# A change to a kernel

A Trainium2 kernel in raw Bass. Each change is traced through the code before it is run; then its result is given, and at the end why.

## The inputs

From the reference program:

~~~python
D_MODEL = 1024
BATCH = 1
SEQ = 256
DEPTH = 1
GRID_W = 64
CTX_LEN = 256
HEAD_DIM = 64
ATTN_HEADS = 8
ATTN_KV_HEADS = 2
GQA_GROUP = ATTN_HEADS // ATTN_KV_HEADS
RET_HEADS = 8
ATTN_WIDTH = ATTN_HEADS * HEAD_DIM
KV_WIDTH = ATTN_KV_HEADS * HEAD_DIM
RET_WIDTH = RET_HEADS * HEAD_DIM
MIX_WIDTH = ATTN_WIDTH + RET_WIDTH
IN_PROJ_WIDTH = ATTN_WIDTH + 2 * KV_WIDTH + 4 * RET_WIDTH
SPLITS = (ATTN_WIDTH, ATTN_WIDTH + KV_WIDTH, ATTN_WIDTH + 2 * KV_WIDTH,
          ATTN_WIDTH + 2 * KV_WIDTH + RET_WIDTH, ATTN_WIDTH + 2 * KV_WIDTH + 2 * RET_WIDTH,
          ATTN_WIDTH + 2 * KV_WIDTH + 3 * RET_WIDTH)
FFN_HIDDEN = -(-8 * D_MODEL // (3 * 256)) * 256
N_MOD = 6
QBLOCK = 128
RET_CHUNK = 128
ROPE_BASE = 10000.0
ATTN_SCALE = HEAD_DIM ** -0.5
EPS = 1e-6
D_MIX = D_MODEL
HGRN_W = D_MIX // 2
CONV_W = D_MIX - HGRN_W
HGRN_HEADS = 4
HGRN_DV = HGRN_W // HGRN_HEADS
HGRN_DK = 128
HGRN_F = HGRN_HEADS * HGRN_DK
CONV_GROUPS = 8
CONV_K = 3
CHUNK = 64
def setup_inputs(seed=0):
    out = dict(first_inputs(seed))
    for name, value in second_inputs(seed + 1).items():
        if name != "x":
            out[name + "_2"] = value
    return out
def setup_inputs(seed=0):
    import zlib
    import numpy as np
    out = dict(_drawn_inputs(seed))
    spreads = {}
    factors = {'g_post_mix': 2.733,
     'g_post_ffn': 2.841,
     'q_norm_g': 8.0,
     'k_norm_g': 8.0,
     'ffn1_norm_2': 5.902,
     'mix_norm_2': 2.919,
     'lb_param_2': 8.0,
     'hgrn_out_norm_2': 8.0,
     'xattn_norm_2': 8.0,
     'mem_norm_2': 8.0,
     'ffn2_norm_2': 24.046,
     'final_norm_2': 8.085}
    for name, (base, spread) in spreads.items():
        noise = np.random.default_rng([zlib.crc32(name.encode()), seed]).standard_normal(out[name].shape)
        drawn = base * np.exp(spread * noise) if base else spread * noise
        out[name] = __import__('jax').numpy.asarray(drawn.astype(out[name].dtype))
    for name, factor in factors.items():
        out[name] = (out[name] * factor).astype(out[name].dtype)
    return out
~~~

## The kernel

This version passes the check below. Parts that the changes do not touch are left out, as marked.

~~~python
from contextlib import ExitStack
import math
import numpy as np
import concourse.bass as bass
from concourse import mybir
F32 = mybir.dt.float32
F32R = mybir.dt.float32r
I32 = mybir.dt.int32
ALU = mybir.AluOpType
ACT = mybir.ActivationFunctionType
AX = mybir.AxisListType
P = 128
T = 256
TB = T // P
D = 1024
KC = D // P
HD = 64
HEADS = 8
# ... lines 19 to 25 left out
MEM_HD = D // MEM_HEADS
EPS = 1e-6
# ... lines 28 to 36 stand in the diff
W_V[1] = W_DN[0] + UP
# ... lines 38 to 44 left out
W_DN[2] = W_UP[2] + 2 * UP
# ... lines 46 to 64 stand in the diff
    mods = []
# ... lines 66 to 79 stand in the diff
_at = 0
# ... lines 81 to 85 left out
N_COLS = _at
# ... lines 87 to 95 left out
    ident = np.eye(P, dtype=np.float32)
    fixed = np.concatenate([ident, np.ones((P, P), np.float32)], axis=1)
# ... lines 98 to 102 left out
    rows = lambda a: np.broadcast_to(a, (P, a.shape[-1]))
    ctx_dist = np.stack([T - 1 - i, T - 1 - (i + P), i, i + P], axis=1)
    inv = (10000.0 ** (-np.arange(HD // 4, dtype=np.float32) / (HD // 4))).astype(np.float32)
    row, col = np.floor(t / 64), t % 64
# ... lines 107 to 112 left out
    src, dst = np.arange(P)[:, None], np.arange(P)[None, :]
# ... lines 114 to 128 left out
    def streamed(self, name, bank):
        self.of[name] = (bank, self.fills[bank], None)
        self.fills[bank] += 1
    def signalled(self, name, bank):
        self.of[name] = (bank, self.fills[bank], self.signals[bank])
        self.fills[bank] += 1
        self.signals[bank] += 1
FIRST_T = [(stage, q) for stage in ("xT", "ctxT") for q in range(4)]
def plan_banks():
    plan = BankPlan()
# ... lines 139 to 147 left out
        for tb in range(TB):
            for half in range(2):
                plan.streamed(("down", f, tb, half), tb * 2 + half)
    def four_transposes(stage, banks=(4, 5, 6, 7)):
        for q, b in enumerate(banks):
            plan.signalled((stage, q), b)
# ... lines 154 to 159 stand in the diff
    plan.signalled(("modT", 0), 7)
    for tile in range(4):
        plan.streamed(("kr", tile), tile)
# ... lines 163 to 170 stand in the diff
    plan.streamed(("mod_row", 2), 7)
    for tb in range(TB):
# ... lines 173 to 176 left out
    for tb in range(TB):
        plan.streamed(("qr", tb), 1 + tb)
    plan.signalled(("kaT", 0), 0)
    for tb in range(TB):
# ... lines 181 to 183 left out
    for q in range(2):
# ... lines 185 to 194 stand in the diff
    plan.streamed(("ret", 1), 2)
# ... lines 196 to 198 left out
        for tb in range(TB):
# ... lines 200 to 213 left out
        for tb, bank in enumerate(banks):
# ... lines 215 to 236 left out
        for tb in range(TB):
# ... lines 238 to 240 left out
        for tb in range(TB):
# ... lines 242 to 246 left out
    for half in range(2):
        for tb in range(TB):
# ... lines 249 to 251 left out
        for tb in range(TB):
# ... lines 253 to 256 left out
def two_blocks_kernel(nc, io):
    plan = plan_banks()
    sems = ExitStack()
    stack = ExitStack()
    named = {}
    def sem(name):
        if name not in named:
            named[name] = sems.enter_context(nc.semaphore(name))
        return named[name]
    with sems, stack:
# ... lines 267 to 276 stand in the diff
        hT_hi = sb("hT_hi", [P, KC, T], F32R)
        hT_lo = sb("hT_lo", [P, KC, T], F32R)
        xn = sb("xn", [P, TB, D])
        gain_row = lambda g, c: memV[:, c, g * 512:(g + 1) * 512]
        over = ExitStack()
# ... lines 282 to 290 stand in the diff
        fixed = sb("fixed", [P, 2 * P])
        cols = sb("cols", [P, N_COLS])
# ... lines 293 to 301 left out
        mod = sb("mod", [P, 48, 2])
# ... lines 303 to 306 left out
        ident = fixed[:, 0:P]
        ones = fixed[:, P:2 * P]
        def col(name, a=0, b=None):
            lo, hi = COLS[name]
            return cols[:, lo + a:(lo + b if b is not None else hi)]
# ... lines 312 to 325 left out
        def carve(start, *shape):
            n = int(np.prod(shape))
            assert start + n <= ARENA, (start, n)
            v = arena[:, start:start + n]
            if len(shape) == 2:
                return v.rearrange("p (a b) -> p a b", b=shape[1])
            if len(shape) == 3:
                return v.rearrange("p (a b c) -> p a b c", b=shape[1], c=shape[2])
            return v
        at = 4096
# ... lines 336 to 342 stand in the diff
        staged = carve(at, 4, 512)
# ... lines 344 to 357 stand in the diff
        ka_all = carve(at, 4, P); at += 512
# ... lines 359 to 368 left out
        row_inv = sb("row_inv", [P, 16])
# ... lines 370 to 374 left out
        at = 2048 + (LEVELS + 2) * P
# ... lines 376 to 396 left out
        bank = [stack.enter_context(nc.psum_tensor(f"bank{b}", [P, 512], F32)) for b in range(8)]
        bank_full = [sem(f"bank{b}_full") for b in range(8)]
# ... lines 399 to 406 stand in the diff
        def free(eng, name):
            b, k, _ = plan.of[name]
            if k:
                eng.wait_ge(bank_read[b], k)
            return bank[b]
        def filled(eng, name):
            b, _, s = plan.of[name]
            eng.wait_ge(bank_full[b], s + 1)
            return bank[b]
        def read_out(eng, name):
            b, k, _ = plan.of[name]
            eng.wait_ge(bank_read[b], k + 1)
        def bank_of(name):
            return bank[plan.of[name][0]]
# ... lines 421 to 434 left out
        def product_done(eng, name, c):
# ... lines 436 to 441 left out
            eng.wait_ge(split_used, unit + 1)
        def x_added(name, tb):
            return lambda eng: [read_out(eng, (*name, tb, c)) for c in range(2)]
        shift_buf = lambda k: shifted_T[:, k % 2, :].rearrange("p (a t) -> p a t", t=T)
# ... lines 446 to 469 stand in the diff
                sp.dma_start(raw[:, u % RING, :], io["weights"][u]).then_inc(raw_ready[u % RING], 16)
# ... lines 471 to 477 left out
            for tb in range(TB):
                sp.wait_ge(sem("out_ready"), tb + 1)
                sp.dma_start(io["out"][tb], xn[:, tb, :]).then_inc(sem("stored"), 16)
            sp.wait_ge(sem("stored"), 16 * TB)
        @block.scalar
        def _(act):
            def high_part(v_slot, u_slot, loads, used, waits=True):
# ... lines 485 to 492 stand in the diff
                while split[0] < min(n, N_W):
                    v = split[0]
                    u = RAW_AT[("w", v)]
                    high_part(v % RING, u % RING, 16 * (u // RING + 1), v - RING + 1, v >= RING)
                    split[0] += 1
            def used(v):
                act.wait_ge(split_used, v + 1)
# ... lines 500 to 505 left out
            def norm_stats(src, ready):
                ready(act)
                n = norms[0]
                norms[0] += 1
                if n:
                    act.wait_ge(sem("norm_rstd"), n)
                act.activation(squares_out[0], src[:, 0, :], ACT.Square, accum_out=ssq[:, 0:1]).then_inc(sem("norm_ss_a"), 1)
                act.wait_ge(sem("norm_ss_a"), n + 1)
# ... lines 514 to 520 stand in the diff
                for q in qs or range(n):
                    if shifted:
                        act.wait_ge(sem("full_T"), shifts[0] + 1)
                        act.activation(hi[:, 2 * q:2 * q + 2, :], shift_buf(shifts[0]), ACT.Copy).then_inc(sem("T_hi"), 1)
# ... lines 525 to 529 left out
                            .then_inc(sem("T_hi"), 1)
# ... lines 531 to 533 left out
                            .then_inc(sem("T_hi"), 1)
            shifts = [0]
            def copy_out(name, dst, func=ACT.Copy, n=512, scale=1.0):
                act.activation(dst, bank_of(name)[:, 0:n], func, scale=scale).then_inc(read_sem(name), 1)
# ... lines 538 to 543 left out
            act.wait_ge(sem("cols_loaded"), 16)
# ... lines 545 to 558 stand in the diff
            split_T(None, shifted=True, hi=hcT_hi, qs=[2, 3])
            act.wait_ge(sem("lg_neg"), 2)
            act.wait_ge(sem("const1_loaded"), 16)
            for fb in range(2):
                for jb in range(TB):
# ... lines 564 to 571 stand in the diff
                    b = filled(act, (name, q))
                    act.activation(dst[:, 2 * q:2 * q + 2, :].rearrange("p a t -> p (a t)"), b[:, :], ACT.Copy)\
                        .then_inc(read_sem((name, q)), 1)
            used(W_IN + 1)
# ... lines 576 to 582 stand in the diff
                copy_out(("vr", tile), vr[:, tile, :])
# ... lines 584 to 614 left out
# ... lines 615 to 621 stand in the diff
            for tb in range(TB):
# ... lines 623 to 631 stand in the diff
# ... lines 632 to 637 left out
            def query_decays(r):
# ... lines 639 to 641 left out
# ... lines 642 to 668 stand in the diff
# ... lines 669 to 673 left out
            for tb in range(TB):
                act.activation(hT_hi[:, 0:4, tb * P:(tb + 1) * P], bank_of(("att", tb))[:, :].rearrange("p (a t) -> p a t", t=P),
                               ACT.Copy).then_inc(sem("T_hi"), 1)
            for r in range(2, HEADS):
# ... lines 678 to 689 stand in the diff
            for tb in range(TB):
                act.wait_ge(sem("ret_centred"), tb + 1)
                act.activation(probs[:, tb, :], xn[:, tb, 512:1024], ACT.Square).then_inc(sem("ret_sq"), 1)
# ... lines 693 to 903 left out
        def _(dve):
            chained = [0]
            def chain(ins):
                chained[0] += 1
# ... lines 908 to 914 stand in the diff
                ins = dve.tensor_tensor(w_lo[:, v_slot, n], raw[:, u_slot, n], w_hi[:, v_slot, n].bitcast(F32), ALU.subtract)
                if last:
                    ins.then_inc(split_ready, 1)
            def low_to(n):
                while lows[0] < min(n, N_W):
                    v = lows[0]
                    low_part(v % RING, RAW_AT[("w", v)] % RING, v + 1)
                    lows[0] += 1
# ... lines 923 to 926 left out
            def norm_stats(src, ready):
                ready(dve)
                n = norms[0]
                norms[0] += 1
                dve.tensor_tensor_reduce(out=squares_out[0], in0=src[:, 1, :], in1=src[:, 1, :], scale=1.0, scalar=0.0,
                                         op0=ALU.mult, op1=ALU.add, accum_out=ssq[:, 1:2]).then_inc(sem("norm_ss_v"), 1)
                dve.wait_ge(sem("norm_rms"), n + 1)
                dve.reciprocal(rstd[:, :], rms[:, :]).then_inc(sem("norm_rstd"), 1)
                dve.wait_ge(sem("norm_rstd"), n + 1)
            def norm_scale(src, dst):
                dve.tensor_scalar(dst[:, 1, :], src[:, 1, :], rstd[:, 1:2], None, ALU.mult).then_inc(sem("xn_v"), 1)
# ... lines 938 to 956 left out
                    dve.wait_ge(sem("T_hi"), hi_seen[0])
# ... lines 958 to 973 left out
                    dve.wait_ge(sem("T_hi"), hi_seen[0])
# ... lines 975 to 1003 left out
            dve.wait_ge(sem("cols_loaded"), 16)
# ... lines 1005 to 1007 left out
            def mod_columns(g):
                b = filled(dve, ("modT", g))
                dve.tensor_tensor(mod[:, 16 * g:16 * g + 16, :].rearrange("p (j b) c -> p j b c", b=4),
                                  b[:, :].rearrange("p (b j r) -> p j b r", b=4, j=4)[:, :, :, 0:2],
# ... lines 1012 to 1019 stand in the diff
            sides = {"xT": ((a_mix[:, :, 0], mod[:, 0:8, 0]), hT_hi, hT_lo), "ctxT": ((a_mix[:, :, 1], mod[:, 0:8, 1]), hcT_hi, hcT_lo)}
            for n in range(4):
                shifted_T_parts([(name, *sides[name[0]]) for name in FIRST_T[2 * n:2 * n + 2]])
                if n < 3:
# ... lines 1024 to 1030 stand in the diff
                g = col("qk_gain", base, base + HD)
# ... lines 1032 to 1035 left out
                dve.tensor_tensor(sn[:, :, 0:half], sin_t[:, :, 0:half], over_heads(g[:, half:HD], TB, half), ALU.mult)
# ... lines 1037 to 1044 stand in the diff
                other = slice(64 * (1 - e), 64 * (1 - e) + 64)
# ... lines 1046 to 1053 left out
            for fb in range(2):
                for jb in range(TB):
                    ins = dve.tensor_tensor(heads(k_fb[:, fb, jb, :]), heads(staged[:, 2 + jb, :]),
# ... lines 1057 to 1063 stand in the diff
            sq = rope_a.rearrange("p (a b) -> p a b", b=P)
            chain(dve.tensor_tensor(sq, kava[:, :, 0:P], kava[:, :, 0:P], ALU.mult))
            dve.reduce_sum(head_ss[:, 0:8], rope_a.rearrange("p (h d) -> p h d", d=HD), AX.X).then_inc(sem("ka_ss"), 1)
# ... lines 1067 to 1116 left out
            def negative_max(s, name, n, scale):
                b = filled(dve, name)
                chain(dve.reduce_max(row_max[:, s:s + 1], b[:, 0:n], AX.X))
                dve.tensor_scalar(row_max[:, s:s + 1], row_max[:, s:s + 1], -scale, None, ALU.mult).then_inc(sem("neg_max"), 1)
# ... lines 1121 to 1127 stand in the diff
                filled(dve, ("krT", 1))
                for tb in range(TB):
# ... lines 1130 to 1142 stand in the diff
                    mod_columns(2)
# ... lines 1144 to 1154 left out
            for r in range(HEADS):
# ... lines 1156 to 1172 left out
                                                   op0=ALU.mult, op1=ALU.mult)
# ... lines 1174 to 1181 stand in the diff
                        dve.wait_ge(sem("T_hi"), hi_seen[0])
# ... lines 1183 to 1189 stand in the diff
                chain(dve.reduce_sum(row_max[:, tb * 8:tb * 8 + 8], heads(b[:, :]), AX.X))
# ... lines 1191 to 1438 left out
        def _(pe):
            def three(out, hi, lo, rhi, rlo, start, stop):
                pe.matmul(out, hi, rhi, start=start, stop=False)
                pe.matmul(out, hi, rlo, start=False, stop=False)
                return pe.matmul(out, lo, rhi, start=False, stop=stop)
# ... lines 1444 to 1455 left out
            def project(v, names, tiles=None, halves=(0, 1), ready=None):
                tiles = tiles or [(hT_hi, hT_lo, 0), (hT_hi, hT_lo, 1)]
                for n, half in enumerate(halves):
                    if ready:
                        ready(half)
                    if n == 0:
                        outs = [free(pe, name) for name in names]
                    unit(v + n, v + n + 1, [(*t, o) for t, o in zip(tiles, outs)], range(4 * half, 4 * half + 4), 512,
                         n == 0, n == 1)
# ... lines 1465 to 1467 left out
            def transpose_input(stage, src):
                scaled[0] += 1
                pe.wait_ge(sem("xn_a"), scaled[0])
                pe.wait_ge(sem("xn_v"), scaled[0])
                transposes(stage, src)
# ... lines 1473 to 1479 left out
            def transposes(stage, src, n=4, qs=None):
                for q in qs or range(n):
# ... lines 1482 to 1486 left out
                    ins.then_inc(full_sem((stage, q)), 1)
            def mod_unit(m):
# ... lines 1489 to 1495 stand in the diff
                    w = raw[:, u % RING, :]
                b = free(pe, ("mod_row", g)) if k == 0 else bank_of(("mod_row", g))
                for j in range(4):
                    ins = pe.matmul(b[32 * j:32 * j + 32, :], silu_c[:, k, :], w[:, 512 * j:512 * j + 512],
                                    start=(k == 0), stop=(k == MOD_K - 1))
                ins.then_inc(mod_used, 1)
# ... lines 1502 to 1507 left out
            def first_transposes(names):
                for stage, q in names:
                    b = free(pe, (stage, q))
# ... lines 1511 to 1531 stand in the diff
                    read_out(pe, (stage, 2 * half + e))
            def first_unit(stage, v, half, tiles, outs, after_high=None):
# ... lines 1534 to 1540 stand in the diff
# ... lines 1541 to 1552 left out
# ... lines 1553 to 1560 stand in the diff
# ... lines 1561 to 1587 left out
            for part, units, tiles in [("vr", 2, both), ("kava", 1, both), ("qa", 2, both[:2]), ("qr", 2, both[:2]),
                                       ("gr", 2, both[:2])]:
                for e in range(units):
                    if e == 0:
                        outs = [free(pe, (part, t)) for t in range(len(tiles))]
# ... lines 1593 to 1600 stand in the diff
# ... lines 1601 to 1609 left out
                    if j < 10:
# ... lines 1611 to 1629 stand in the diff
                    pe.wait_ge(split_ready, v + 1)
                    outs = [(free(pe, ("memV", c, tb)) if half == 0 else bank_of(("memV", c, tb))) for tb in range(TB)]
                    for tb in range(TB):
                        t = slice(tb * P, (tb + 1) * P)
                        for e in range(4):
# ... lines 1635 to 1638 left out
# ... lines 1639 to 1648 stand in the diff
# ... lines 1649 to 1651 left out
            def scores(s):
                h, tb = s // 2, s % 2
                j, kv = h % GROUP, h // GROUP
                b = free(pe, ("scores", s))
                pe.matmul(b[:, :], qaT[:, j, tb * P:(tb + 1) * P], kaT[:, kv, :],
                          start=True, stop=True).then_inc(full_sem(("scores", s)), 1)
# ... lines 1658 to 1668 left out
            def retained(r):
# ... lines 1670 to 1672 left out
                for ib in range(TB):
# ... lines 1674 to 1677 left out
                    for fb in range(2):
# ... lines 1679 to 1706 stand in the diff
# ... lines 1707 to 1717 left out
# ... lines 1718 to 1724 stand in the diff
# ... lines 1725 to 1743 left out
            def ffn(f, stage):
# ... lines 1745 to 1774 left out
                def down(k):
# ... lines 1776 to 1789 left out
                    ins.then_inc(split_used, 1)
                down(0)
# ... lines 1792 to 1800 stand in the diff
# ... lines 1801 to 1980 left out
def lay_out(a):
    f = lambda name: np.asarray(a[name])
    halves = lambda w: [w[512 * h:512 * h + 512].reshape(4, P, -1).transpose(1, 0, 2).reshape(P, UNIT) for h in range(2)]
    whole = lambda w: w.reshape(KC, P, 256).transpose(1, 0, 2).reshape(P, UNIT)
    def project(w, halves_order=(0, 1)):
        return [halves(w[:, c:c + 512])[h] for c in range(0, w.shape[1], 512) for h in halves_order]
# ... lines 1987 to 1991 left out
# ... lines 1992 to 2000 stand in the diff
# ... lines 2001 to 2005 left out
    for at in (512, 0, 1024, 2560, 3072, 2048, 1536):
# ... lines 2007 to 2011 left out
    mods = [f("w_mod")[0][k * P:(k + 1) * P, g * UNIT:(g + 1) * UNIT] for g in range(N_MOD // MOD_K) for k in range(MOD_K)]
    units = {"w": w, "mod": mods}
    col = lambda v: v.reshape(-1, P).T
# ... lines 2015 to 2027 left out
# ... lines 2028 to 2034 stand in the diff
# ... lines 2035 to 2043 left out
    io = {name[3:]: nc.dram_tensor(name, v.shape, mybir.dt.from_np(v.dtype), kind="ExternalInput").ap()
          for name, v in arrays.items()}
# ... lines 2046 to 2050 left out
~~~

## The check

Each version is built for the chip and then run in the instruction-level simulator with its race detector on. The run must end, and the outputs must be finite and agree with the reference within bounds. A version can fail by a data race, a semaphore race, a deadlock, NaN or inf, wrong values, a read of memory that it has not written, or a refusal by the build. The simulator fills memory that was never written with NaN and refuses most reads of bytes that still belong to an earlier tile. The race detector takes semaphore waits and drains, with what follows from them, as order. Queue order serves between TensorE's matmuls and transposes, except in the row-tile case below; on another engine it does not order a compute instruction's write after an earlier compute instruction's read, whatever the distance. It also counts as data races, when nothing orders them, two engines on one PSUM bank and 32-partition quadrant, reads included; two matmuls from different row tiles of one tiling mode into one bank and quadrant; and two Pool instructions in which different Q7 cores both read or both write the same 16 partitions, the cores being counted from each operand's start partition. A wait on an engine's compute instruction covers its earlier compute instructions. Most reads of SBUF or PSUM bytes last written under another tensor's name are refused, padding included.

## Change 1, to the kernel above

~~~diff
--- before.py
+++ after.py
@@ -28,9 +28,9 @@
 UNIT = 2048
 RING = 3
 LEVELS = 7
-W_IN = 0
-W_KV = W_IN + 11
-W_OUT = W_KV + 4
+W_K = 0
+W_IN = W_K + 4
+W_OUT = W_IN + 11
 W_V = [W_OUT + 4, 0]
 W_UP = [W_V[0] + 2, 0, 0]
 W_DN = [W_UP[0] + 2 * UP, 0, 0]
@@ -46,19 +46,25 @@
 N_W = W_DN[2] + UP
 N_MOD = 24
 MOD_K = 8
-STREAM = [("w", W_IN), ("w", W_IN + 1)]
+STREAM = [("w", v) for v in range(W_IN + 2)]
+OWN_MODS = {}
 MODS_BEHIND = {W_IN + 2: 2, W_IN + 3: 2, W_IN + 4: 2, W_IN + 5: 2, W_IN + 7: 1, W_IN + 8: 1, W_IN + 9: 1, W_IN + 10: 1,
-               W_KV: 2, W_KV + 1: 2}
-W_REG = W_OUT + RING + 1
+               W_OUT: 2, W_OUT + 1: 2}
+W_REG = W_OUT + 2
+while (N_W - W_REG) % RING:
+    W_REG += 1
 _m = MOD_K
 for _v in range(W_IN + 2, W_REG):
     STREAM.append(("w", _v))
     for _ in range(MODS_BEHIND.get(_v, 0)):
-        STREAM.append(("mod", _m))
+        if _m % 2:
+            STREAM.append(("mod", _m))
+        else:
+            OWN_MODS[_v] = _m
         _m += 1
 assert _m == N_MOD
 STREAM += [("w", v) for v in range(W_REG, N_W)]
-HEAD_UNITS = W_REG + N_MOD - MOD_K
+HEAD_UNITS = W_REG + (N_MOD - MOD_K) // 2
 RAW_AT = {unit: u for u, unit in enumerate(STREAM)}
 def mods_behind(v):
     u = RAW_AT[("w", v)] + 1
@@ -66,14 +72,10 @@
     while STREAM[u][0] == "mod":
         mods.append(STREAM[u][1])
         u += 1
-    return mods
-BEHIND_SCORES, BEHIND_WEIGHTED = 1, 2
-HEAD_QUANTA = 2
-KEY_STEPS = {6: 0, 11: 1}
-HIGH_STEPS = {0: W_KV + 2, 6: W_KV + 3, 11: W_OUT}
-LOW_STEPS = {1: (W_KV + 2, 0), 2: (W_KV + 2, 1), 7: (W_KV + 3, 0), 8: (W_KV + 3, 1), 12: (W_OUT, 0), 13: (W_OUT, 1)}
-HIGH_HEADS = {2: W_OUT + 1}
-LOW_HEADS = {2: W_OUT + 1}
+    return sorted(mods + [OWN_MODS[v]] if v in OWN_MODS else mods)
+AHEAD = 3
+HIGH_STEPS = {0: W_OUT + 2}
+LOW_STEPS = {2: (W_OUT + 2, 0), 3: (W_OUT + 2, 1)}
 MOD_STEP, MOD_T_STEP = 1, 3
 VALUES_AHEAD = (13, 8)
 COLS = {}
@@ -154,6 +156,10 @@
     def values(c, banks):
         for tb in range(TB):
             plan.streamed(("memV", c, tb), banks[tb])
+    for q in range(4):
+        plan.signalled(("memT", q), q)
+    for u, b in enumerate([0, 1, 3, 0]):
+        plan.streamed(("memK", u), b)
     plan.streamed(("mod_row", 0), 7)
     for n, name in enumerate(FIRST_T):
         plan.signalled(name, [4, 5, 6, 2, 4, 5, 6, 4][n])
@@ -163,8 +169,6 @@
     plan.streamed(("mod_row", 1), 7)
     for tile, b in enumerate([4, 5, 6, 0]):
         plan.streamed(("vr", tile), b)
-    for q, b in enumerate([1, 2, 3, 1]):
-        plan.signalled(("memT", q), b)
     for tile, b in enumerate([1, 2, 3, 4]):
         plan.streamed(("kava", tile), b)
     plan.signalled(("modT", 1), 7)
@@ -185,10 +189,8 @@
         plan.signalled(("qrT", q), 3 + q)
     plan.signalled(("modT", 2), 7)
     for s in range(2 * HEADS):
-        plan.signalled(("scores", s), s % 2)
+        plan.signalled(("scores", s), [0, 1, 6][s % 3])
         plan.signalled(("probsT", s), 2)
-    for u in range(4):
-        plan.streamed(("memK", u), 6 + u % 2)
     plan.streamed(("att", 0), 4)
     plan.streamed(("att", 1), 5)
     plan.streamed(("ret", 0), 0)
@@ -267,10 +269,6 @@
         def sb(name, shape, dt=F32):
             return stack.enter_context(nc.sbuf_tensor(name, shape, dt))
         raw = sb("raw", [P, RING, UNIT])
-        over = ExitStack()
-        first_hi = over.enter_context(nc.sbuf_tensor("first_hi", [P, RING, UNIT], F32))
-        first_lo = over.enter_context(nc.sbuf_tensor("first_lo", [P, RING, UNIT], F32))
-        over.close()
         w_hi = sb("w_hi", [P, RING, UNIT], F32R)
         w_lo = sb("w_lo", [P, RING, UNIT], F32R)
         x = sb("x_res", [P, TB, D])
@@ -282,9 +280,6 @@
         memT_hi = over.enter_context(nc.sbuf_tensor("memT_hi", [P, KC, T], F32R))
         over.close()
         rows = sb("rows", [P, TB, D])
-        over = ExitStack()
-        first_memT = over.enter_context(nc.sbuf_tensor("first_memT", [P, UNIT], F32))
-        over.close()
         memT_lo = sb("memT_lo", [P, KC, T], F32R)
         memKT = sb("memKT", [P, KC, T])
         memV = sb("memV", [P, TB, D])
@@ -336,7 +331,7 @@
         qaT, kaT = carve(0, PAIRS, T), carve(1024, KV_HEADS, 4 * P)
         qrT = carve(2048, PAIRS, T)
         krT = xn[:].rearrange("p b d -> p (b d)").rearrange("p (h t) -> p h t", t=T)
-        mem_in = memKT[:].rearrange("p k t -> p (k t)").rearrange("p (b d) -> p b d", d=D)
+        mem_in = memV
         const1 = carve(at, N_CONST1); at += N_CONST1
         vr = carve(at, 4, 512); ctx_in = carve(at, TB, D); at += 2048
         kava = carve(at, 4, 256); at += 1024
@@ -344,14 +339,16 @@
         decay_arg, decay_mat = carve(at, P), carve(at + 384, 384)
         decay_mats = [decay_mat]
         q_decs, q_decayeds = [carve(at + 768, 2, T)], [carve(at + 1280, 2, T)]; at += 2048
+        krn_qrn = carve(at, UNIT)
         krn = carve(at, TB, 512); y_mix = carve(at, TB, D); at += 1024
         qrn = carve(at, TB, 512); at += 1024
         qan = carve(at, TB, 512); at += 1024
         k_fb = carve(at, 2, TB, 512)
         ret_p, probs = carve(at, 2, 2 * T), carve(at + 1024, 2, 512); at += 2048
+        prob_bufs = [probs[:, 0, :], probs[:, 1, :], krn[:, 0, :]]
         gain_diag = [qrn.rearrange("p a n -> p (a n)"), qan.rearrange("p a n -> p (a n)")]
         decay_mats.append(probs[:, 0, 0:384])
-        rope_a, rope_b = carve(at, 512), carve(at + 512, 512); probsT = carve(at, 2, 4 * P); at += 1024
+        rope_a, rope_b, ropes_ab = carve(at, 512), carve(at + 512, 512), carve(at, 1024); probsT = carve(at, 2, 4 * P); at += 1024
         q_decs.append(probsT[:, 0, :].rearrange("p (a t) -> p a t", t=T))
         q_decayeds.append(probsT[:, 1, :].rearrange("p (a t) -> p a t", t=T))
         silu_gr = carve(at, TB, 512); tables = carve(at, 4, TB * HD); at += 1024
@@ -399,8 +396,9 @@
         bank_read = [sem(f"bank{b}_read") for b in range(8)]
         raw_ready = [sem(f"raw_ready{s}") for s in range(RING)]
         mod_used = sem("mod_used")
-        first_mod = [(first_lo if m % 2 else first_hi)[:, m // 2, :] for m in range(6)]
-        first_mod += [first_memT[:], memKT[:].rearrange("p k t -> p (k t)")]
+        first_mod = [carve(0, UNIT), carve(UNIT, UNIT), k_fb.rearrange("p a b n -> p (a b n)"),
+                     staged.rearrange("p a n -> p (a n)"), krn_qrn]
+        own_mod = memV[:].rearrange("p b d -> p (b d)")
         hi_ready = sem("hi_ready")
         split_ready = sem("split_ready")
         split_used = sem("split_used")
@@ -446,24 +444,45 @@
         block = stack.enter_context(nc.Block())
         @block.sync
         def _(sp):
-            after = {RAW_AT[("w", W_IN + 2)]: [(const1, io["const1"], "const1_loaded")],
-                     RAW_AT[("w", W_IN + 3)]: [(mem_in, io["mem"], "mem_loaded")]}
-            sp.dma_start(cols[:], io["cols"]).then_inc(sem("cols_loaded"), 16)
-            sp.dma_start(fixed[:], io["fixed"]).then_inc(sem("fixed_loaded"), 16)
-            for m in range(MOD_K):
-                sp.dma_start(first_mod[m], io["first_mods"][m]).then_inc(sem(f"mod_loaded{m}"), 16)
-                if m == 0:
-                    sp.dma_start(x[:], io["x"]).then_inc(sem("x_loaded"), 16)
-            for u in range(2):
-                sp.dma_start(raw[:, u, :], io["weights"][u]).then_inc(raw_ready[u], 16)
-            sp.dma_start(ctx_in, io["ctx"]).then_inc(sem("ctx_loaded"), 16)
-            for u in range(2, HEAD_UNITS):
+            def unit_in(u):
                 if u >= RING:
                     raw_free(sp, u)
                 sp.dma_start(raw[:, u % RING, :], io["weights"][u]).then_inc(raw_ready[u % RING], 16)
-                for dst, src, name in after.get(u, []):
-                    sp.wait_ge(mod_used, MOD_K)
-                    sp.dma_start(dst, src).then_inc(sem(name), 16)
+            def mod_in(m):
+                if m >= len(first_mod):
+                    sp.wait_ge(mod_used, m - len(first_mod) + 1)
+                sp.dma_start(first_mod[m % len(first_mod)], io["first_mods"][m]).then_inc(sem(f"mod_loaded{m}"), 16)
+            sp.dma_start(cols[:], io["cols"]).then_inc(sem("cols_loaded"), 16)
+            sp.dma_start(fixed[:], io["fixed"]).then_inc(sem("fixed_loaded"), 16)
+            sp.dma_start(mem_in[:], io["mem"]).then_inc(sem("mem_loaded"), 16)
+            mod_in(0)
+            unit_in(W_K)
+            mod_in(1)
+            unit_in(W_K + 1)
+            mod_in(2)
+            sp.dma_start(x[:], io["x"]).then_inc(sem("x_loaded"), 16)
+            mod_in(3)
+            unit_in(W_K + 2)
+            mod_in(4)
+            mod_in(5)
+            unit_in(W_K + 3)
+            mod_in(6)
+            mod_in(7)
+            unit_in(W_IN)
+            unit_in(W_IN + 1)
+            sp.dma_start(ctx_in, io["ctx"]).then_inc(sem("ctx_loaded"), 16)
+            for q in range(4):
+                filled(sp, ("memT", q))
+            for u in range(W_IN + 2, HEAD_UNITS):
+                unit_in(u)
+                kind, v = STREAM[u]
+                if kind == "w" and v in OWN_MODS:
+                    m = OWN_MODS[v]
+                    if m > MOD_K:
+                        sp.wait_ge(mod_used, m - 1)
+                    sp.dma_start(own_mod, io["own_mods"][(m - MOD_K) // 2]).then_inc(sem("own_mod_loaded"), 16)
+                if u == RAW_AT[("w", W_IN + 2)]:
+                    sp.dma_start(const1, io["const1"]).then_inc(sem("const1_loaded"), 16)
             first = len(STREAM) - HEAD_UNITS
             for u in range(HEAD_UNITS, HEAD_UNITS + RING):
                 raw_free(sp, u)
@@ -485,8 +504,6 @@
                 act.wait_ge(raw_ready[u_slot], loads)
                 if waits:
                     act.wait_ge(split_used, used)
-                else:
-                    act.wait_ge(mod_used, 2 * v_slot + 2)
                 act.activation(w_hi[:, v_slot, :], raw[:, u_slot, :], ACT.Copy).then_inc(hi_ready, 1)
             split = [0]
             def split_to(n):
@@ -514,7 +531,7 @@
                 act.wait_ge(sem("norm_ss_v"), n + 1)
                 act.activation(rms[:, :], ssq[:, :], ACT.Sqrt, scale=1.0 / D, bias=eps[:, 0:1]).then_inc(sem("norm_rms"), 1)
                 act.wait_ge(sem("norm_rstd"), n + 1)
-            squares_out = [memV[:, 0, :]]
+            squares_out = [qan.rearrange("p a n -> p (a n)")]
             def norm_scale(src, dst):
                 act.activation(dst[:, 0, :], src[:, 0, :], ACT.Copy, scale=rstd[:, 0:1]).then_inc(sem("xn_a"), 1)
             def split_T(stage, gain=None, shifted=False, hi=hT_hi, n=4, qs=None, first=0):
@@ -545,14 +562,28 @@
             act.activation(silu_c[:, :, 0:2], col("cond").rearrange("p (k c) -> p k c", c=2), ACT.Silu).then_inc(sem("silu_c"), 1)
             act.activation(lg_rows[:, :], col("decay_rows"), ACT.Exp).then_inc(sem("lg_exp"), 1)
             act.activation(lg_pairs[:, :], col("decay_pairs"), ACT.Exp).then_inc(sem("lg_exp"), 1)
+            def keys_out(u):
+                used(W_K + u)
+                copy_out(("memK", u), memKT[:, 2 * u:2 * u + 2, :].rearrange("p a t -> p (a t)"))
+            norm_stats(mem_in, lambda e: e.wait_ge(sem("mem_loaded"), 16))
+            norm_scale(mem_in, mem_in)
+            split_to(W_K + 1)
+            split_T("memT", col("mem_norm"), hi=memT_hi)
+            split_to(W_K + 2)
             norm_stats(x, lambda e: e.wait_ge(sem("x_loaded"), 16))
             norm_scale(x, xn)
+            keys_out(0)
+            split_to(W_K + 3)
+            keys_out(1)
+            split_to(W_K + 4)
+            keys_out(2)
             mod_row_out(0)
             split_to(W_IN + 1)
+            keys_out(3)
             split_T(None, shifted=True, hi=hT_hi, qs=[0, 1])
             split_to(W_IN + 2)
             norm_stats(ctx_in, lambda e: e.wait_ge(sem("ctx_loaded"), 16))
-            norm_scale(ctx_in, rows)
+            norm_scale(ctx_in, ctx_in)
             split_T(None, shifted=True, hi=hT_hi, qs=[2, 3])
             split_T(None, shifted=True, hi=hcT_hi, qs=[0, 1])
             split_to(W_IN + 3)
@@ -564,8 +595,6 @@
                     a = act.activation(ctx_decay[:, 2 * fb + jb, :], lg_rows[:, 8 * fb:8 * fb + 8], ACT.Exp,
                                        scale=c1("ctx_dist", 2 * fb + jb, 2 * fb + jb + 1))
                     a.then_inc(sem("ctx_decay"), 1)
-            norm_stats(mem_in, lambda e: e.wait_ge(sem("mem_loaded"), 16))
-            norm_scale(mem_in, mem_in)
             split_to(W_IN + 4)
             def queries_out(name, dst, qs=(0, 1)):
                 for q in qs:
@@ -576,7 +605,6 @@
             for tile in range(4):
                 copy_out(("kr", tile), staged[:, tile, :])
             split_to(W_IN + 5)
-            split_T("memT", col("mem_norm"), hi=memT_hi)
             split_to(W_IN + 6)
             used(W_IN + 3)
             for tile in range(4):
@@ -615,7 +643,7 @@
             used(W_IN + 8)
             for tb in range(TB):
                 copy_out(("qr", tb), staged[:, 2 + tb, :])
-            split_to(W_KV + 2)
+            split_to(W_OUT + 2)
             queries_out("qaT", qaT)
             act.wait_ge(sem("rope_done"), 6)
             used(W_IN + 10)
@@ -623,9 +651,9 @@
                 copy_out(("gr", tb), silu_gr[:, tb, :])
             def attention_probs(s):
                 act.wait_ge(sem("neg_max"), s + 1)
-                if s >= 2:
-                    filled(act, ("probsT", s - 2))
-                act.activation(probs[:, s % 2, :], bank_of(("scores", s))[:, :], ACT.Exp, scale=HD ** -0.5,
+                if s >= AHEAD:
+                    filled(act, ("probsT", s - AHEAD))
+                act.activation(prob_bufs[s % AHEAD], bank_of(("scores", s))[:, :], ACT.Exp, scale=HD ** -0.5,
                                bias=row_max[:, s:s + 1], accum_out=row_sum[:, s:s + 1]).then_inc(read_sem(("scores", s)), 1)
             def decays(r):
                 act.wait_ge(sem("decay_arg"), r + 1)
@@ -642,27 +670,22 @@
                 act.activation(q_dec[:, 0, :], c1("from_start"), ACT.Exp, scale=lg_pairs[:, r // 2:r // 2 + 1])
                 act.activation(q_dec[:, 1, :], c1("to_end"), ACT.Exp, scale=lg_pairs[:, 4 + r // 2:5 + r // 2])\
                     .then_inc(sem("q_dec"), 1)
-            def keys_out(u):
-                used(W_KV + u)
-                copy_out(("memK", u), memKT[:, 2 * u:2 * u + 2, :].rearrange("p a t -> p (a t)"))
             def values_out(c):
                 used(W_V[c] + 1)
                 for tb in range(TB):
                     copy_out(("memV", c, tb), memV[:, tb, c * 512:(c + 1) * 512])
-            attention_probs(0)
-            attention_probs(1)
+            for s in range(AHEAD):
+                attention_probs(s)
             queries_out("qrT", qrT)
             for s in range(2 * HEADS):
                 b = filled(act, ("probsT", s))
                 if s >= 2:
                     act.wait_ge(sem("att_step"), s - 1)
                 act.activation(probsT[:, s % 2, :], b[:, :], ACT.Copy).then_inc(read_sem(("probsT", s)), 1)
-                if s + 2 < 2 * HEADS:
-                    attention_probs(s + 2)
+                if s + AHEAD < 2 * HEADS:
+                    attention_probs(s + AHEAD)
                 if s in HIGH_STEPS:
                     split_to(HIGH_STEPS[s] + 1)
-                if s in KEY_STEPS:
-                    keys_out(KEY_STEPS[s])
                 if s == MOD_T_STEP - 1:
                     mod_row_out(2)
                 if s == 2 * HEADS - 2:
@@ -678,12 +701,6 @@
                 if r % 2 == 0:
                     query_decays(r)
                 decays(r)
-                if r == 2:
-                    keys_out(2)
-                if r in HIGH_HEADS:
-                    split_to(HIGH_HEADS[r] + 1)
-            keys_out(3)
-            split_to(W_OUT + 3)
             act.activation(silu_gr[:].rearrange("p a n -> p (a n)"), silu_gr[:].rearrange("p a n -> p (a n)"), ACT.Silu)\
                 .then_inc(sem("silu_gr"), 1)
             load_table(ACT.Sqrt)
@@ -908,7 +925,7 @@
                 ins.then_inc(sem("dve_chain"), 1)
                 dve.wait_ge(sem("dve_chain"), chained[0])
             norms = [0]
-            squares_out = [memV[:, 1, :]]
+            squares_out = [ropes_ab]
             lows = [0]
             def low_part(v_slot, u_slot, count, n=slice(0, UNIT), last=True):
                 dve.wait_ge(hi_ready, count)
@@ -1012,8 +1029,14 @@
                                   col("b_mod", 16 * g, 16 * g + 16).rearrange("p (j b) -> p j b", b=4).unsqueeze(3)
                                   .to_broadcast([P, 4, 4, 2]), ALU.add).then_inc(read_sem(("modT", g)), 1)
                 read_out(dve, ("modT", g))
+            norm_stats(mem_in, lambda e: e.wait_ge(sem("mem_loaded"), 16))
+            norm_scale(mem_in, mem_in)
+            low_to(W_K + 1)
+            split_T("memT", col("mem_norm"), hi=memT_hi, lo=memT_lo)
+            low_to(W_K + 2)
             norm_stats(x, lambda e: e.wait_ge(sem("x_loaded"), 16))
             norm_scale(x, xn)
+            low_to(W_K + 4)
             mod_columns(0)
             chain(dve.tensor_scalar(a_mix[:], mod[:, 8:16, :], 1.0, None, ALU.add))
             chain(dve.tensor_tensor(a_mix[:], a_mix[:], heads_bc(col("g_pre_mix"), 8, 2), ALU.mult))
@@ -1024,7 +1047,7 @@
                     low_to(W_IN + n + 1)
                 if n == 0:
                     norm_stats(ctx_in, lambda e: e.wait_ge(sem("ctx_loaded"), 16))
-                    norm_scale(ctx_in, rows)
+                    norm_scale(ctx_in, ctx_in)
             dve.wait_ge(sem("const1_loaded"), 16)
             half = HD // 2
             for n, base in ((0, 0), (1, HD)):
@@ -1037,8 +1060,6 @@
                 chain(dve.tensor_tensor(sn[:, :, half:HD], sin_t[:, :, half:HD], over_heads(g[:, 0:half], TB, half), ALU.mult))
             dve.wait_ge(sem("ctx_decay"), 4)
             chain(dve.tensor_scalar(ctx_decay[:], ctx_decay[:], HD ** -0.5, None, ALU.mult))
-            norm_stats(mem_in, lambda e: e.wait_ge(sem("mem_loaded"), 16))
-            norm_scale(mem_in, mem_in)
             read_out(dve, ("ctxT", 3))
             filled(dve, ("ctxT", 3))
             for e in range(2):
@@ -1057,7 +1078,6 @@
                                             heads_bc(ctx_decay[:, 2 * fb + jb, :], HEADS, HD), ALU.mult)
             ins.then_inc(sem("kr_done"), 1)
             low_to(W_IN + 5)
-            split_T("memT", col("mem_norm"), hi=memT_hi, lo=memT_lo)
             low_to(W_IN + 7)
             mod_columns(1)
             read_out(dve, ("kava", 3))
@@ -1121,7 +1141,7 @@
             def normalise(s):
                 read_out(dve, ("scores", s))
                 chain(dve.reciprocal(row_inv[:, s:s + 1], row_sum[:, s:s + 1]))
-                dve.tensor_scalar(probs[:, s % 2, :], probs[:, s % 2, :], row_inv[:, s:s + 1], None, ALU.mult)\
+                dve.tensor_scalar(prob_bufs[s % AHEAD], prob_bufs[s % AHEAD], row_inv[:, s:s + 1], None, ALU.mult)\
                     .then_inc(sem("probs_ready"), 1)
             def retention_queries():
                 read_out(dve, ("qr", 1))
@@ -1130,13 +1150,13 @@
                     rope(staged[:, 2 + tb, :], c1("rope_cos", tb * HD, (tb + 1) * HD), c1("rope_sin", tb * HD, (tb + 1) * HD),
                          heads(qrn[:, tb, :]), HEADS, (krn[:, 0, :], krn[:, 1, :]))
             retention_queries()
-            low_to(W_KV + 2)
-            for s in range(2):
+            low_to(W_OUT + 2)
+            for s in range(AHEAD):
                 negative_max(s, ("scores", s), 512, HD ** -0.5)
             for s in range(2 * HEADS):
                 normalise(s)
-                if s + 2 < 2 * HEADS:
-                    negative_max(s + 2, ("scores", s + 2), 512, HD ** -0.5)
+                if s + AHEAD < 2 * HEADS:
+                    negative_max(s + AHEAD, ("scores", s + AHEAD), 512, HD ** -0.5)
                 if s in LOW_STEPS:
                     low_half(*LOW_STEPS[s])
                 if s == MOD_T_STEP + 1:
@@ -1174,8 +1194,6 @@
                 ins.then_inc(read_sem(("ret_scores", r)), 1)
                 if r + 2 < HEADS:
                     decay_of(r + 2)
-                if r in LOW_HEADS:
-                    low_to(LOW_HEADS[r] + 1)
                 if r == 1:
                     for tb in range(TB):
                         hi_seen[0] += 1
@@ -1183,7 +1201,6 @@
                         t = slice(tb * P, (tb + 1) * P)
                         dve.tensor_tensor(hT_lo[:, 0:4, t], bank_of(("att", tb))[:, :].rearrange("p (a t) -> p a t", t=P),
                                           hT_hi[:, 0:4, t].bitcast(F32), ALU.subtract).then_inc(read_sem(("att", tb)), 1)
-            low_to(W_OUT + 3)
             dve.wait_ge(sem("ret_step"), HEADS)
             for tb in range(TB):
                 b = bank_of(("ret", tb))
@@ -1489,7 +1506,10 @@
                 g, k = m // MOD_K, m % MOD_K
                 if g == 0:
                     pe.wait_ge(sem(f"mod_loaded{m}"), 16)
-                    w = first_mod[m]
+                    w = first_mod[m % len(first_mod)]
+                elif m % 2 == 0:
+                    pe.wait_ge(sem("own_mod_loaded"), 16 * ((m - MOD_K) // 2 + 1))
+                    w = own_mod
                 else:
                     u = RAW_AT[("mod", m)]
                     pe.wait_ge(raw_ready[u % RING], 16 * (u // RING + 1))
@@ -1511,21 +1531,48 @@
                     for e in range(2):
                         for tb in range(TB):
                             ins = pe.transpose(b[:, e * T + tb * P:e * T + (tb + 1) * P],
-                                               (xn if stage == "xT" else rows)[:, tb, (2 * q + e) * P:(2 * q + e + 1) * P], ident)
+                                               (xn if stage == "xT" else ctx_in)[:, tb, (2 * q + e) * P:(2 * q + e + 1) * P], ident)
                     ins.then_inc(full_sem((stage, q)), 1)
             pe.wait_ge(sem("silu_c"), 1)
-            for m in range(4):
-                mod_unit(m)
+            def key_products(u):
+                v = W_K + u
+                pe.wait_ge(split_ready, v + 1)
+                b = free(pe, ("memK", u))
+                for i in range(2):
+                    for k in range(KC):
+                        w = slice(k * 256 + i * P, k * 256 + (i + 1) * P)
+                        ins = three(b[:, i * T:(i + 1) * T], w_hi[:, v % RING, w], w_lo[:, v % RING, w], memT_hi[:, k, :],
+                                    memT_lo[:, k, :], k == 0, k == KC - 1)
+                        if i == 1 and k == KC - 1:
+                            ins.then_inc(split_used, 1)
+                        yield
+            def take(products, n):
+                for _ in range(n):
+                    next(products)
+            mod_unit(0)
             pe.wait_ge(sem("fixed_loaded"), 16)
-            pe.wait_ge(sem("xn_a"), 1)
-            pe.wait_ge(sem("xn_v"), 1)
-            first_transposes(FIRST_T[0:2])
+            transpose_input("memT", mem_in)
+            mod_unit(1)
+            for q in range(4):
+                read_out(pe, ("memT", q))
+            take(key_products(0), 16)
+            mod_unit(2)
+            take(key_products(1), 16)
+            pe.wait_ge(sem("xn_a"), 2)
+            pe.wait_ge(sem("xn_v"), 2)
+            first_transposes(FIRST_T[0:4])
+            mod_unit(3)
+            take(key_products(2), 16)
             for m in range(4, 6):
                 mod_unit(m)
-            first_transposes(FIRST_T[2:4])
-            for m in range(6, 8):
-                mod_unit(m)
+            keys = key_products(3)
+            take(keys, 8)
+            mod_unit(6)
+            take(keys, 4)
+            mod_unit(7)
+            take(keys, 2)
             mod_T(0)
+            take(keys, 2)
             scaled[0] += 2
             def inputs(stage, half):
                 for e in range(2):
@@ -1534,7 +1581,7 @@
                 pe.wait_ge(hi_ready, v + 1)
                 for e in range(4):
                     if e % 2 == 0:
-                        pe.wait_ge(sem("T_hi"), FIRST_T.index((stage, 2 * half + e // 2)) + 1)
+                        pe.wait_ge(sem("T_hi"), 4 + FIRST_T.index((stage, 2 * half + e // 2)) + 1)
                     for (hi, lo, tb), out in zip(tiles, outs):
                         pe.matmul(out[:, :], hi[:, 4 * half + e, tb * P:(tb + 1) * P], w_hi[:, v % RING, e * 512:(e + 1) * 512],
                                   start=(half == 0 and e == 0), stop=False)
@@ -1553,8 +1600,8 @@
                 if stage == "ctxT":
                     ins.then_inc(split_used, 1)
             def context_T():
-                pe.wait_ge(sem("xn_a"), 2)
-                pe.wait_ge(sem("xn_v"), 2)
+                pe.wait_ge(sem("xn_a"), 3)
+                pe.wait_ge(sem("xn_v"), 3)
                 first_transposes(FIRST_T[4:6])
             def states():
                 pe.wait_ge(sem("kr_done"), 1)
@@ -1593,8 +1640,6 @@
                     ks, n = (range(4 * e, 4 * e + 4), 512) if units == 2 else (range(8), 256)
                     unit(W_IN + j, W_IN + j + 1, [(*t, o) for t, o in zip(tiles, outs)], ks, n, e == 0, e == units - 1,
                          before.get(j, {}))
-                    if j == 2:
-                        transpose_input("memT", mem_in)
                     if j == 4:
                         mod_T(1)
                     if j == 5:
@@ -1611,19 +1656,6 @@
                         for m in mods_behind(W_IN + j + 2):
                             mod_unit(m)
                     j += 1
-            def memory_products():
-                for u in range(4):
-                    v = W_KV + u
-                    pe.wait_ge(split_ready, v + 1)
-                    b = free(pe, ("memK", u))
-                    for i in range(2):
-                        for k in range(KC):
-                            w = slice(k * 256 + i * P, k * 256 + (i + 1) * P)
-                            ins = three(b[:, i * T:(i + 1) * T], w_hi[:, v % RING, w], w_lo[:, v % RING, w], memT_hi[:, k, :],
-                                        memT_lo[:, k, :], k == 0, k == KC - 1)
-                            if i == 1 and k == KC - 1:
-                                ins.then_inc(split_used, 1)
-                            yield
             def value_products(c):
                 for half in range(2):
                     v = W_V[c] + half
@@ -1639,10 +1671,6 @@
                             if tb == 1 and e == 3:
                                 ins.then_inc(split_used, 1)
                             yield
-            products = memory_products()
-            def fill(quanta):
-                for _ in range(quanta):
-                    next(products)
             pe.wait_ge(sem("keys_padded"), 1)
             for name, n in (("krT", 2), ("kaT", 1), ("qaT", 2)):
                 for q in range(n):
@@ -1679,28 +1707,27 @@
                         ins = pe.matmul(o, q_decayeds[r // 2 % 2][:, fb, ib * P:(ib + 1) * P], state[:, fb, r, :],
                                         start=False, stop=(fb == 1))
                 ins.then_inc(sem("ret_step"), 1)
-            scores(0)
-            scores(1)
+            for s in range(AHEAD):
+                scores(s)
             pe.wait_ge(sem("rope_done"), 8)
             transposes("qrT", qrn, 2)
             for s in range(2 * HEADS):
-                if s + 2 < 2 * HEADS:
-                    scores(s + 2)
-                fill(BEHIND_SCORES)
-                if s:
-                    weighted(s - 1)
-                fill(BEHIND_WEIGHTED)
+                if s + AHEAD < 2 * HEADS:
+                    scores(s + AHEAD)
+                if s >= 2:
+                    weighted(s - 2)
                 if s == MOD_STEP:
-                    for m in mods_behind(W_KV + 1):
+                    for m in mods_behind(W_OUT + 1):
                         mod_unit(m)
                 if s == MOD_T_STEP:
                     mod_T(2)
                 pe.wait_ge(sem("probs_ready"), s + 1)
                 b = free(pe, ("probsT", s))
                 for kb in range(4):
-                    ins = pe.transpose(b[:, kb * P:(kb + 1) * P], probs[:, s % 2, kb * P:(kb + 1) * P], ident)
+                    ins = pe.transpose(b[:, kb * P:(kb + 1) * P], prob_bufs[s % AHEAD][:, kb * P:(kb + 1) * P], ident)
                 ins.then_inc(full_sem(("probsT", s)), 1)
-            weighted(2 * HEADS - 1)
+            for s in (2 * HEADS - 2, 2 * HEADS - 1):
+                weighted(s)
             def retention_scores(r):
                 b = free(pe, ("ret_scores", r))
                 for jb in range(TB):
@@ -1718,7 +1745,6 @@
             for r in range(HEADS):
                 if r + 1 < HEADS:
                     retention_scores(r + 1)
-                fill(HEAD_QUANTA)
                 retained(r)
             mix_out(0, 0)
             mix_out(0, 1)
@@ -1792,9 +1818,6 @@
                 gate_T(UP - 1, [n + 1 for n in fills(UP - 1)], g0 + UP - 1)
                 for k in range(1, UP):
                     down(k)
-            def take(products, n):
-                for _ in range(n):
-                    next(products)
             values = value_products(0)
             take(values, VALUES_AHEAD[0])
             transpose_input("ffn0T", xn)
@@ -1992,9 +2015,9 @@
     w_in, w_in2 = f("w_in")[0], f("w_in_2")[0]
     cut = lambda w, at: w[:, at:at + 512]
     kr, vr, qa, qr, gr = (cut(w_in, at) for at in (1280, 1792, 0, 768, 2304))
-    w = project(kr) + project(vr) + [whole(w_in[:, 512:768])] + project(qa) + project(qr) + project(gr)
     w_kv = f("w_kv_mem_2")[0]
-    w += [whole(w_kv[:, c:c + 256]) for c in range(0, D, 256)]
+    w = [whole(w_kv[:, c:c + 256]) for c in range(0, D, 256)]
+    w += project(kr) + project(vr) + [whole(w_in[:, 512:768])] + project(qa) + project(qr) + project(gr)
     values = project(w_kv[:, D:])
     w_out = f("w_out")[0]
     w_out = np.concatenate([w_out[:512].reshape(KV_HEADS, GROUP, HD, D).transpose(1, 0, 2, 3).reshape(512, D), w_out[512:]])
@@ -2028,7 +2051,7 @@
     fixed, const1, const2 = shape_constants()
     out = {
         "weights": np.stack([units[kind][n] for kind, n in STREAM]),
-        "first_mods": np.stack(mods[:MOD_K]),
+        "first_mods": np.stack(mods[:MOD_K]), "own_mods": np.stack(mods[MOD_K::2]),
         "cols": np.concatenate([small[name] for name in COLS], axis=1),
         "x": tiles(f("x")), "ctx": tiles(f("ctx")), "mem": tiles(f("mem_2")),
         "fixed": fixed, "const1": const1, "const2": const2,
~~~

### Trace

1. Hunks in order.
 - Constants: W_K=0, W_IN=4, W_OUT=15. Even mods from 8 up leave STREAM for OWN_MODS; W_REG and HEAD_UNITS change.
 - Steps: AHEAD=3, new HIGH_STEPS and LOW_STEPS.
 - Bank plan: memT moves to banks 0-3, memK to 0,1,3,0, scores to 0,1,6.
 - Buffers: first_hi, first_lo and first_memT go. mem_in and own_mod are memV. The first mods rotate through five arena pieces. The third probability buffer is krn[:, 0, :]. Squares go to qan (ACT) and rope_a/rope_b (DVE).
 - SP: new load order; sems mod_loaded, own_mod_loaded.
 - ACT, DVE, PE: memory norm, memT and memK run first. ctx is scaled in place. T_hi, xn_a and xn_v counts shift.
 - Attention: three scores ahead; weighted lags by two.
 - lay_out: weights reordered, own_mods added.

2. Do the mod lists still come in order? W_IN+2..W_IN+5 carry 8/9, 10/11, 12/13, 14/15. W_IN+7..W_IN+10 carry 16, 17, 18, 19. W_OUT carries 20/21 and W_OUT+1 carries 22/23. Evens become OWN_MODS, and `sorted(mods + [OWN_MODS[v]] ...)` restores order. STREAM's head holds 6 + (W_REG-6) + 8 = W_REG+8 = HEAD_UNITS. `mods[MOD_K::2]` gives 8,10,...,22, index (m-8)//2, which matches both uses. lay_out puts the four key units first and then the eleven input units, so the count agrees.

3. First mods: m=5 goes to slot 0 after `mod_used` 1, m=6 to slot 1 after 2, m=7 to k_fb after 3. Each wait covers the previous reader. Slots are 0..2047, 2048..4095, k_fb, staged, and krn with qrn. Do squares overlap them? qan lies between qrn and k_fb, and ropes_ab lies after the 2048 of k_fb/probs, so no. Each square output is 1024 wide and each buffer holds 1024. Later writers of these pieces follow modT 0, which follows mod 7 on PE.

4. mem_in. ACT squares row block 0 and waits for norm_ss_a and norm_rstd, then scales in place; DVE does block 1 and waits for norm_rms. PE's transpose_input waits for xn_a and xn_v at 1. SP runs `filled(sp, ("memT", q))` for four q before own mod 8 overwrites memV. For m=10 it waits for mod_used 9, so mod 8 has been read; for m=22 it waits for 21. Is that a cycle? mods_behind(W_OUT) runs at j=9 and needs nothing SP issues behind m=22, so it closes.

5. Head, trip by trip.
 - ACT v=0 splits, DVE lows it, and split_ready reaches 1. PE reads out memT 0-3 and runs 16 quanta of key 0; split_used increments before the sixteenth yield.
 - ACT v=3 waits for split_used 1 and raw_ready[0] at 32. SP's unit_in(3) needs the low part of v=0, which is done.
 - Key 2 needs split_ready 3, reached by DVE's `low_to(W_K + 4)`. That call also waits for hi_ready 4, which ACT gives after keys_out(1).
 - Key 3 takes 8+4+2+2=16. ACT's mod_row_out(0) follows split_to(W_K+4), so nothing waits on a later item of its own queue.

6. Banks. Bank 0: memT0, memK0, memK3, kr0. Bank 1: memT1, memK1, kr1. Bank 2: memT2, xT 3, kr2. Bank 3: memT3, memK2, kr3. PE issues in that order per bank. keys_out(3), which kr0's `free` waits for, needs key 3's product, which PE issues before kr, so that `free` is met.

7. Counts. T_hi has 4 from memT, and first_unit adds 4. xn_a is mem 1, x 2, ctx 3; context_T waits for 3. `scaled` is 1+2=3. All agree with later transpose_input calls.

8. memT_hi shares its bytes with rows: its stack is closed just before rows is allocated. Could the context scaling destroy memT_hi before key 3 ends? `norm_scale(ctx_in, ctx_in)` no longer writes rows, and PE transposes ctx_in. ctx_in shares arena bytes with vr, which ACT writes after `used(W_IN + 3)`; that wait on PE covers the transposes.

9. Attention ring. PE at step s issues scores(s+3) into the bank of scores s, freed by exp s. attention_probs(s+3) waits for filled probsT s, so that buffer's transposes are done. ACT copy s into probsT[s%2] waits for att_step s-1, that is weighted(s-2), which PE issues at step s ahead of transpose s. At s=0 nothing is weighted; at s=2 weighted(0); at s=15 weighted(13), then 14 and 15 follow the loop. No cycle appears.

10. krn[:, 0, :] as buffer 2: it is rope scratch in retention_queries and the source of krT. attention_probs(2) waits for neg_max 3. DVE issues that after the ropes, and it depends on scores(2), issued after the krT transposes. y_mix covers the same bytes but comes after mixing.

11. decay_mats[1] is `probs[:, 0, 0:384]`. Formerly probs 0 served even s, last 14; now it serves s%3==0, last 15, filled by ACT at step 12. If ACT writes the r=1 decay at `if s == 2 * HEADS - 2:`, it clobbers probabilities 15 before their transpose. The body of that branch is left out; after the loop, at s=15, ACT has waited for filled probsT 15 and the write would be safe. The printed lines do not settle where r=1 stands, so this stays the main doubt.

12. Weights. Before attention split_to(W_OUT+2) covers v=16, needing split_used 14 (W_IN+9). HIGH_STEPS[0] adds v=17, needing split_used 15 (W_IN+10) and a raw slot freed by mod 21 at j=9; both precede step 0. LOW_STEPS at 2 and 3 replace the removed low_to(W_OUT+3), so the removed waits have a counterpart. keys_out is fully moved to the head.

13. The gain rows in memV need gain_diag in qrn or qan; qrn is free only after the qrT transposes. Mod 22 reads own_mod at step 1. Where the gain code stands is left out, though PE's product must come after qrn is reused.

14. Weighing: no certain fault was found. The riskiest new access is in-place ctx and memory data sharing with vr and own_mod; `filled(sp, ("memT", q))` and `used(W_IN + 3)` close it. The remaining danger is probs 0 being reused at step 14, which would give wrong values or a race. The forecast is a pass, held with moderate confidence.

Verdict before the run: it passes the check (chance of passing: 64 in 100).

### Result

The version passed the check. It also gave the right result on a Trainium2 chip.

## Why change 1 passed

A near version read memory that it had not written, or went out of bounds:

~~~text
RuntimeError: Attempt to read data for sbuf tensor hT_hi (id: 10) accessed memory that's uninitialized
~~~

From that version to this one:

~~~diff
--- before.py
+++ after.py
@@ -1582,5 +1582,5 @@
                 for e in range(4):
                     if e % 2 == 0:
-                        pe.wait_ge(sem("T_hi"), FIRST_T.index((stage, 2 * half + e // 2)) + 1)
+                        pe.wait_ge(sem("T_hi"), 4 + FIRST_T.index((stage, 2 * half + e // 2)) + 1)
                     for (hi, lo, tb), out in zip(tiles, outs):
                         pe.matmul(out[:, :], hi[:, 4 * half + e, tb * P:(tb + 1) * P], w_hi[:, v % RING, e * 512:(e + 1) * 512],
~~~

`sem("T_hi")` is one running count of high parts written by ACT. The change puts `split_T("memT", col("mem_norm"), hi=memT_hi)` at the head of ACT's queue, so its four quarters take counts 1 to 4. Quarters `xT` 0 to 3 now end at 5 to 8 and `ctxT` 0 to 3 at 9 to 12. The changed wait in `first_unit`, `4 + FIRST_T.index((stage, 2 * half + e // 2)) + 1`, asks for exactly those counts.

The near version lacks the `4 +`. Its first `xT` wait is for 1, which the memory's quarters already satisfy. `pe.wait_ge(hi_ready, v + 1)` does not help: `split_to(W_IN + 1)` stands before the `split_T` that fills `hT_hi`. PE's matmul can thus read `hT_hi` before ACT writes it. The message names `hT_hi` as uninitialized; that the reader is this matmul is likely, since the message does not name the instruction. In the kernel before the change, the memory's split came after the eight first quarters, so the unshifted wait was right.

The rule comes from the code: a wait on a shared count stands for a particular write only while the number of earlier increments is as assumed. The near version was not run on a chip. The version with the shifted wait passed the check and ran correctly on one.

The trace in hindsight. The forecast was right. Step 7 decided it: "T_hi has 4 from memT, and first_unit adds 4" is the offset whose absence broke the near version. Step 11 left open whether the `decay_mats[1]` write reaches `probs[:, 0, 0:384]` before the transposes of step 15; its body is left out, and the pass shows that no fault arose there. The same holds for step 13's gain rows, whose place was a guess. Step 14 named in-place `ctx_in` and `own_mod` as the riskiest, not the `T_hi` count. Steps 9 and 10 lean partly on left-out bodies, such as that of `weighted` and the source of `krT`.

To carry over. When a change moves a producer ahead of others that increment the same semaphore, recount every absolute wait on that semaphore, because a wait left at its old value can be met by the moved producer's increments.
